# A change to a kernel

A Trainium2 kernel in Tile. Each change is traced through the code before it is run; then its result is given, and at the end why.

## The inputs

From the reference program:

~~~python
D_MODEL = 1024
BATCH = 1
SEQ = 512
DEPTH = 2
HEAD_DIM = 64
GROUP_HEADS = 4
GROUP_WIDTH = GROUP_HEADS * HEAD_DIM
N_GROUPS = 4
MIX_WIDTH = N_GROUPS * GROUP_WIDTH
BLOCK = 128
NEG_INF = -1e30
FOX_H = GROUP_HEADS
FOX_BIAS_INIT = 3.0
MLA_H = GROUP_HEADS
MLA_Q_RANK = D_MODEL // 4
MLA_KV_RANK = D_MODEL // 8
MLA_NOPE = HEAD_DIM
MLA_ROPE = HEAD_DIM // 2
MLA_V = HEAD_DIM
ROPE_THETA = 10000.0
SB_H = GROUP_HEADS
SWA_H = GROUP_HEADS
SWA_KV_H = 2
WINDOW = 128
D_FF = ((8 * D_MODEL + 767) // 768) * 256
ALPHA = (2.0 * DEPTH) ** 0.25
BETA = (8.0 * DEPTH) ** -0.25
SPLIT_SIZES = (
    FOX_H * HEAD_DIM, FOX_H * HEAD_DIM, FOX_H * HEAD_DIM, FOX_H,
    MLA_Q_RANK, MLA_KV_RANK, MLA_ROPE,
    SB_H * HEAD_DIM, SB_H * HEAD_DIM, SB_H * HEAD_DIM,
    SWA_H * HEAD_DIM, SWA_KV_H * HEAD_DIM, SWA_KV_H * HEAD_DIM,
)
IN_WIDTH = sum(SPLIT_SIZES)
ATT_HEADS = 8
ATT_KV_HEADS = 2
IDX_HEADS = 8
IDX_DIM = 64
TOPK_MAX = 256
Q_BLOCK = 128
RWKV_HEADS = 4
RWKV_HEAD = 64
def setup_inputs(seed=0):
    out = dict(first_inputs(seed))
    for name, value in second_inputs(seed + 1).items():
        if name != "x":
            out[name + "_2"] = value
    return out
def setup_inputs(seed=0):
    import zlib
    import numpy as np
    out = dict(_drawn_inputs(seed))
    spreads = {}
    factors = {'mla_g_q': 5.295,
     'mla_g_kv': 3.622,
     'swa_sinks': 3.17,
     'mix_g': 2.682,
     'att_q_norm_2': 8.0,
     'att_k_norm_2': 8.0,
     'rwkv_a0_2': 3.95,
     'rwkv_gn_w_2': 6.208,
     'rwkv_gn_b_2': 6.321,
     'rwkv_v0_2': 200.0,
     'rwkv_v_down_2': 64.0,
     'rwkv_v_up_2': 64.0,
     'gdn_o_norm_2': 5.386}
    for name, (base, spread) in spreads.items():
        noise = np.random.default_rng([zlib.crc32(name.encode()), seed]).standard_normal(out[name].shape)
        drawn = base * np.exp(spread * noise) if base else spread * noise
        out[name] = __import__('jax').numpy.asarray(drawn.astype(out[name].dtype))
    for name, factor in factors.items():
        out[name] = (out[name] * factor).astype(out[name].dtype)
    return out
~~~

## The kernel

This version passes the check below. Parts that the changes do not touch are left out, as marked.

~~~python
import math
from contextlib import ExitStack
import numpy as np
import concourse.bass as bass
import concourse.tile as tile
from concourse import mybir
F32 = mybir.dt.float32
F32R = mybir.dt.float32r
BF = mybir.dt.bfloat16
I32 = mybir.dt.int32
AF = mybir.ActivationFunctionType
OP = mybir.AluOpType
AX = mybir.AxisListType.X
PSUM = bass.MemoryType.PSUM
T = 512
D = 1024
KT = 8
F = 2816
FT = 22
# ... lines 20 to 23 left out
NWR = 3
NWS = 3
HEAD = 1
PRE1 = 3
PRE2 = 4
NPRE = 4
# ... lines 30 to 58 stand in the diff
    def __init__(self, tc, ctx):
        self.tc = tc
        self.nc = nc = tc.nc
        pool = lambda n, **k: ctx.enter_context(tc.tile_pool(name=n, bufs=1, **k))
# ... lines 63 to 68 left out
    def load_consts(self, cst, spec, base=False):
        if base:
            cs = self.cp.tile([128, cst.shape[1]], F32, name="cs0")
            self.c0 = {}
        else:
            cs = self.cp.tile([128, CSTW], F32, name=self.nm("cs"), tag="cst", bufs=1)[:, :cst.shape[1]]
        self.nc.sync.dma_start(cs, cst)
        out, o = dict(self.c0), 0
        for name, w in spec:
            out[name] = cs[:, o:o + w]
            o += w
        self.c = out
        if base:
            for i, n in enumerate((1024, 256, 128)):
                out["col%d" % n] = out["inv"][:, i + 1:i + 2]
            out["bd2"], out["bd64"] = out["inv"][:, 4:6], out["inv"][:, 6:8]
            self.c0, self.ident = out, out["ident"]
        return out
    def e(self, site):
        return self.nc.gpsimd if site in GP else self.nc.vector
# ... lines 89 to 93 left out
    def hit(self, key, n):
        self.hits[key] = self.hits.get(key, 0) + 1
        if self.hits[key] == n:
            self.done.add(key)
    def weave(self, streams, fill, ys):
# ... lines 99 to 101 left out
        while self.live or fill:
# ... lines 103 to 107 left out
            if s is None or s[0] > self.t:
# ... lines 109 to 111 left out
            assert s is not None, [s[0] for s in self.live + fill]
            self.t = max(self.t, s[0])
            y = next(s[1], None)
            if y is None:
# ... lines 116 to 129 left out
    def tr(self, out, src, ident=None):
        self.t += 0.21
        self.nc.tensor.transpose(out, src, self.ident if ident is None else ident)
    def S(self, name, dtype=F32, w=T):
        if w <= 128:
            t = self.sp.tile([128, 128], dtype, name=self.nm(name), tag="q", bufs=NQUART)
        elif w <= 256:
            t = self.sp.tile([128, 256], dtype, name=self.nm(name), tag="h", bufs=NHALF)
        else:
            t = self.sp.tile([128, SLOT], dtype, name=self.nm(name), tag="s", bufs=NSLOT)
        return t[:, :w]
    def P(self, name, tag="s", w=512):
        return self.pp.tile([128, 512], F32, name=self.nm(name), tag=tag, bufs={"s": 4, "o": 2, "d": 2}[tag])[:, :w]
# ... lines 143 to 151 left out
    def evac(self, ps, eng, scale=None, name="pe"):
        t = self.S(name, w=ps.shape[-1])
        if scale is not None:
            self.nc.scalar.activation(t, ps, AF.Copy, scale=scale)
        else:
            self.copy(eng, t, ps)
        return t
    def split(self, src, name, w=T, gain=None):
        nc = self.nc
        hi, lo = self.S(name + "h", F32R, w), self.S(name + "l", F32R, w)
        if gain is None:
            nc.scalar.copy(hi, src)
            nc.vector.tensor_sub(lo, src, hi.bitcast(F32))
        else:
            nc.scalar.activation(hi, src, AF.Copy, scale=gain)
            nc.vector.scalar_tensor_tensor(lo, src, gain, hi.bitcast(F32), op0=OP.mult, op1=OP.subtract)
        return hi, lo
    def weight(self, src, nk, m, name="w", eng=None, slots=False):
        nc = self.nc
        n = nk * m
        raw = self.wp.tile([128, 1024], F32, name=self.nm(name), tag="wr", bufs=NWR)[:, :n]
        nc.sync.dma_start(raw, src)
# ... lines 174 to 199 left out
    def tjob(self, src, nk, m, xs, fin, wait=None, name="pj"):
        def run(w):
            if wait:
                yield wait
# ... lines 204 to 235 left out
    def lead(self, srcs, nk, m, name):
        self.first = [self.weight(w, nk, m, name, None, True) for w in srcs]
# ... lines 238 to 240 left out
    def project(self, E, src, xd, parts, scale, st, mean, last, wgu):
# ... lines 242 to 251 left out
        for n in range(len(parts)):
# ... lines 253 to 260 left out
            yield from self.dense([self.tjob(w[j], len(ms), 128, ms, lambda ps, j=j: add(n, j, ps), None, "wo")
                                   for j in range(KT)])
    def gemm(self, acc, w, xs):
        for k, x in enumerate(xs):
            self.mm3(acc, w[k], x, k == 0, k == KT - 1)
    def gemmx(self, a, b, w, xs):
        for k, x in enumerate(xs):
            for acc, r in ((a, slice(0, 256)), (b, slice(256, 514))):
                self.mm3(acc, w[k], (x[0][:, r], x[1][:, r]), k == 0, k == KT - 1)
# ... lines 270 to 275 left out
    def spill(self, x):
        d = self.dp.tile([KT, 128, T], F32, name=self.nm("xd"), tag="xd", bufs=2)
        for j in range(KT):
            self.nc.sync.dma_start(d[j], x[j])
        return d
    def refill(self, d):
        x = []
        for j in range(KT):
# ... lines 284 to 287 left out
    def sums(self, st, x, j, mean=True):
        nc = self.nc
        S = lambda n: self.S(n, w=x.shape[-1])
        if j == 0:
            st["s"], st["q"] = (x if mean else None), S("sq")
            nc.scalar.activation(st["q"], x, AF.Square)
        else:
            if mean:
                if j == 1:
                    a = S("sx")
                    self.e("sx").tensor_add(a, st["s"], x)
                    st["s"] = a
                else:
                    (nc.vector if j == KT - 1 else self.e("sx")).tensor_add(st["s"], st["s"], x)
            sq = S("sqj")
            nc.scalar.activation(sq, x, AF.Square)
            nc.vector.tensor_add(st["q"], st["q"], sq)
    def colstats(self, st, mean, tag="d"):
        n = st["q"].shape[-1] // 128
        ps = self.P("cst", tag)
        for i in range(2 if mean else 1):
            for t in range(n):
                self.mm(ps[:, n * i + t:n * i + t + 1], st["qs"[i]][:, t * 128:t * 128 + 128], self.c["col1024"])
        return ps
    def rows(self, col, ps=None):
        n = col.shape[-1]
        ps = self.P("rowp")[:, :n * 128] if ps is None else ps
        for t in range(n):
            self.mm(ps[:, t * 128:t * 128 + 128], col[:, t:t + 1].to_broadcast([128, 128]), self.ident)
        return ps
    def hcol(self, sqs, col):
        ps = self.P("hc", w=8 * len(sqs))
        for i, sq in enumerate(sqs):
            for t in range(4):
                self.mm(ps[:, 8 * i + 2 * t:8 * i + 2 * t + 2], sq[:, t * 128:t * 128 + 128], col)
        return ps
    def hrows(self, m, i):
        ps = self.P("hr")
# ... lines 326 to 330 left out
    def rsqrt(self, y, a, scale=1.0):
# ... lines 332 to 340 left out
        if scale != 1.0:
            nc.vector.tensor_scalar(y, y, scale, None, op0=OP.mult)
    def rs_col(self, ps, eps, w):
        a, m = self.small("rsa", w), self.small("rsc", w)
        self.nc.vector.tensor_scalar(a, ps[:, :w], eps, None, op0=OP.add)
        self.rsqrt(m, a)
        return m
    def lngain(self, gcol, bcol, f=None):
        nc = self.nc
        out = self.mp.tile([128, KT, 4], F32R, name=self.nm("gb"), tag="gb", bufs=2)
        g = gcol
        for i, v in enumerate((gcol, bcol)):
            if f is not None:
                t = self.mp.tile([128, KT], F32, name=self.nm("gf"), tag="gf", bufs=2)
# ... lines 355 to 361 left out
    def presplit(self, x, j, gains):
        nc = self.nc
        g, gb = gains
        hi, lo = self.S("psh", F32R, 514), self.S("psl", F32R, 514)
        self.e("gb").tensor_copy(hi[:, 512:514], gb[:, j, 0:2])
        self.e("gb").tensor_copy(lo[:, 512:514], gb[:, j, 2:4])
        nc.scalar.activation(hi[:, 0:512], x, AF.Copy, scale=g[:, j:j + 1])
        nc.vector.scalar_tensor_tensor(lo[:, 0:512], x, g[:, j:j + 1], hi[:, 0:512].bitcast(F32), op0=OP.mult, op1=OP.subtract)
        return hi, lo
    def unfold(self, t, rows, m):
        nc = self.nc
        rs, nb = rows
        u = self.S("uf")
        nc.vector.tensor_mul(t, t, rs)
        nc.scalar.activation(u, nb, AF.Identity, bias=m[:, 1:2], scale=m[:, 0:1])
        nc.vector.tensor_add(t, t, u)
    def lnrows(self, st):
        nc = self.nc
        ps = self.colstats(st, True)
        m = self.small("lnm")
        t, mean = self.small("lnt", 4), self.small("lnu", 4)
        nc.vector.tensor_copy(mean, ps[:, 4:8])
        nc.vector.tensor_mul(t, mean, mean)
# ... lines 385 to 394 stand in the diff
        ts, out = [], []
        for i in range(KT + 2):
            if i < KT:
                t = self.S("lnt")
                nc.vector.tensor_mul(t, x[i], rs)
                (nc.vector if i % 3 == 2 else self.e("ln")).tensor_add(t, t, nb)
                ts.append(t)
            j = i - 1
            if 0 <= j < KT:
                af = dict(bias=bcol[:, j:j + 1], scale=gcol[:, j:j + 1])
                nc.scalar.activation(x[j], ts[j], AF.Identity, **af)
                if split:
# ... lines 407 to 410 left out
            if j >= 0:
                if split:
# ... lines 413 to 417 left out
    def gnorm(self, ts, n, gcols, name, out):
# ... lines 419 to 424 left out
        ps = self.P("nps", w=4)
        for t in range(4):
            for i, sq in enumerate(sqs):
                self.mm(ps[:, t:t + 1], sq[:, t * 128:t * 128 + 128], self.c["col%d" % n], i == 0, i == len(sqs) - 1)
        m = self.rs_col(ps, 1e-6, 4)
        yield 2.5
        r = self.rows(m)
        for i, t in enumerate(ts):
            nc.vector.scalar_tensor_tensor(t, t, gcols[:, i:i + 1], r, op0=OP.mult, op1=OP.mult)
            out.append(self.split(t, name))
        yield 2.0
    def gateup(self, wgu, f):
        return [self.weight(wgu[i, f], KT, 128, "gu"[i], None, f < SLOTF) for i in range(2)]
    def swiglu(self, xs, wgu, wdn, evac, stats, ahead, finish=None, npre=0):
        nc = self.nc
        ws, raw, h = dict(self.head), [], [None] * FT
        self.head = {}
        def get(f, n):
            for f2 in range(f, min(n, FT)):
# ... lines 444 to 468 stand in the diff
            s = self.S("silu")
# ... lines 470 to 506 stand in the diff
                if half and ahead and j == KT - 3:
                    ahead()
                acc = self.P("dn", "do"[j % 2])
                for a, b in ((0, 6), (6, HALF)):
# ... lines 511 to 513 left out
                evac(half, j, acc)
    def pair(self, wait, score, vget, bias, i, first, out, fin, sinks=None):
        nc = self.nc
        for w in wait:
# ... lines 518 to 520 left out
        ps, ms = [], []
        for h in range(2):
# ... lines 523 to 525 left out
            nc.vector.tensor_tensor_reduce(out=p, in0=s[:, :w], in1=bias(h, i, n), scale=1.0, scalar=3.0e38, op0=OP.add,
                                           op1=OP.min, accum_out=m[:, 0:1])
            if sinks is not None:
# ... lines 529 to 532 left out
        for h in range(2):
            m, p = ms[h], ps[h]
            if sinks is not None:
                nc.scalar.activation(m[:, 3:4], sinks[h], AF.Exp, bias=m[:, 0:1])
            nc.scalar.activation(p, p, AF.Exp, bias=m[:, 0:1], scale=-1.0, accum_out=m[:, 1:2])
        yield 2.0
        ds = []
        for h in range(2):
            m = ms[h]
            if sinks is not None:
# ... lines 543 to 545 left out
            if h < DGA:
                nc.scalar.activation(d, self.ident, AF.Copy, scale=m[:, 2:3])
# ... lines 548 to 552 left out
        for h in range(2):
            t = self.P("pt", w=w)
            for j in range(n):
                self.mm(t[:, j * 128:(j + 1) * 128], ps[h][:, j * 128:(j + 1) * 128], ds[h])
            pts.append(self.evac(t, "av"[h], name="pT"))
        yield 1.5
        o = self.P("ot", "o", w=128)
        for j in range(n):
            for h in range(2):
# ... lines 562 to 567 stand in the diff
        bt = lambda n, src, dt, w=128: (self.cp.tile([128, w], dt, name=n), src)
        self.identb, s0 = bt("identb", c["ident"], BF)
        self.maskb, s1 = bt("maskb", c["zmask"][:, 384:512], BF)
        self.smaskb, s2 = bt("smaskb", c["smask"], BF)
        self.ntri_r, s3 = bt("ntri_r", c["ntriS"], F32R)
        self.nones_r, s4 = bt("nones_r", c["inv"][:, 0:1].to_broadcast([128, 128]), F32R)
        for d, s in ((self.identb, s0), (self.maskb, s1), (self.smaskb, s2), (self.ntri_r, s3), (self.nones_r, s4)):
            nc.vector.tensor_copy(d, s)
    def block1(self, l, x, xs, pre, a):
        nc, c = self.nc, self.c
        self.done.clear()
        self.hits.clear()
# ... lines 580 to 584 left out
        w1 = a["w_in1"][l]
        E, done = {}, self.done
        def proj(i, name, eng, scale=None):
            def fin(ps):
                E[name] = self.evac(ps, eng, scale)
                done.add(name)
            return self.tjob(w1[i], KT, 128, lambda: xs, fin)
# ... lines 592 to 599 left out
        def uq_fin(h):
            def fin(ps):
                q = self.S("mq")
                nc.scalar.activation(q[0:64], ps[0:64], AF.Copy, scale=-(96.0 ** -0.5))
# ... lines 604 to 621 left out
        def kv_run(w):
            for t2 in range(2):
# ... lines 624 to 628 left out
                E["mv", t2] = self.evac(ps, "v")
                self.hit("mla", 10)
                yield 0
        def v_fin(t, ps):
            E["v", t] = self.evac(ps, "av"[t % 2])
            self.hit("v", 4)
        grp = {"v": self.kjobs(a["w_in1v"][l], 512, range(4), lambda: xs, v_fin),
# ... lines 636 to 638 left out
               "c": [self.tjob(w1[3], KT, 128, lambda: xs, misc_fin)],
# ... lines 640 to 642 left out
        jobs = [j for n in ORDER1 for j in grp.get(n, [])]
        st = {}
        E["parts"] = []
        def norm(names, n, gcols, key):
            for k in names:
                yield k
            out = []
            yield from self.gnorm([E[k] for k in names], n, gcols, "ns", out)
            E[key] = out
            done.add(key)
# ... lines 653 to 657 left out
        def mixt(g, j):
            E.setdefault(("mix", g), [None, None])
            if E["mix", g][j] is None:
                E["mix", g][j] = self.S("mix")
            return E["mix", g][j]
        def swa_prep():
# ... lines 664 to 668 left out
            E["wv"] = self.evac(ps, "a")
# ... lines 670 to 686 left out
        def fox_prep():
# ... lines 688 to 697 left out
            nc.scalar.activation(fe, fe, AF.Exp, scale=-1.0)
# ... lines 699 to 711 left out
            for h in range(4):
                ps = self.P("cbp")
                self.mm(ps, self.ident[0:4, h:h + 1].to_broadcast([4, 128]), crow[0:4])
                E["cb", h] = self.evac(ps, "av"[h % 2])
# ... lines 716 to 726 left out
        def sb(p):
# ... lines 728 to 732 left out
            for h, kt in hk:
# ... lines 734 to 736 left out
                z, e = self.S("sz", w=wd(kt)), self.S("se", w=wd(kt))
# ... lines 738 to 741 left out
            for u in hk:
                ex = nc.scalar.activation(zs[u][1], zs[u][1], AF.Exp, scale=-1.0)
# ... lines 744 to 748 left out
            for u in hk:
                z, e = zs[u]
                nc.vector.scalar_tensor_tensor(e, z, 0.0, e, op0=OP.max, op1=OP.add)
                self.e("se").tensor_mul(e[:, 0:128], e[:, 0:128], c["smul"])
                yield 0.7
                sps[u] = self.split(e, "sp", w=wd(u[1]))
# ... lines 755 to 778 left out
        if pre:
            raw = []
            def early(job, i):
                def run(w):
                    a, b = self.P("pjp", "d", 256), self.P("pjx", "s", 258)
                    self.gemmx(a, b, w, pre[0])
                    raw.append(self.unpack(a, b, "av"[i % 2], "pr") + (job[5],))
                    yield 0
                return job[:3] + (run, job[4])
            jobs[:NPRE] = [early(j, i) for i, j in enumerate(jobs[:NPRE])]
        feed = self.dense(jobs, 4, self.led())
        if pre:
# ... lines 791 to 797 stand in the diff
                        next(todo)
                    except StopIteration as e:
                        x, xs = e.value
                        break
            for t, m, fin in raw:
                self.unfold(t, rows, m)
                fin(t)
            xd = self.spill(x)
        else:
            xd = a["xT"]
# ... lines 808 to 812 left out
        self.weave([swa_prep(), fox_prep(), norm(("cq0", "cq1"), 256, vec[:, 40:42], "cqs"),
                    norm(("ckv",), 128, vec[:, 42:43], "ckvs"), *self.lanes([sb(0), sb(1)], LSB),
# ... lines 815 to 818 left out
        def finish(rows):
            return (yield from self.ln(x, rows, G(8), G(16), True)), None
        st2, xp2 = {}, []
        gains2 = self.lngain(G(24), G(32), self.vec2[:, 0:8] if l else None)
        def ev(half, j, acc):
            if half == 0:
                nc.vector.scalar_tensor_tensor(x[j], x[j], ALPHA, acc, op0=OP.mult, op1=OP.add)
            else:
                nc.vector.tensor_add(x[j], x[j], acc)
                xp2.append(self.presplit(x[j], j, gains2))
                self.sums(st2, x[j], j)
        def ahead():
# ... lines 831 to 839 stand in the diff
            st, out = {}, []
            def each(x, j):
# ... lines 842 to 857 stand in the diff
        def ev(half, j, acc):
            nc.vector.scalar_tensor_tensor(x[j], acc, 0.5, x[j], op0=OP.mult, op1=OP.add)
# ... lines 860 to 866 stand in the diff
        nc = self.nc
        self.load_consts(cst, C2_COLS)
        z = self.S("zero")
        nc.vector.memset(z, 0.0)
# ... lines 871 to 875 left out
    def diag16(self, X, n, Y):
# ... lines 877 to 881 left out
        N, Z, W = (self.S(n, w=256) for n in ("dgN", "dgZ", "dgW"))
# ... lines 883 to 885 left out
        self.e("dz").tensor_copy(Z, self.c["eye16"])
# ... lines 887 to 900 left out
    def merges(self, X, Y, RH, fin):
# ... lines 902 to 909 left out
        def tr(t, name, eng):
# ... lines 911 to 913 left out
            return self.evac(ps, eng, name=name)
        sl = lambda t: (lambda h: t[:, h * 128:h * 128 + 128])
        pt = self.P("iXT")
        for h in range(4):
            self.tr(pt[:, h * 128:h * 128 + 128], X[:, h * 128:h * 128 + 128])
        CT = self.S("iCT")
        mask = lambda b: c[f"m{b}"][:, None, :].to_broadcast([128, 4, 128])
        nc.vector.tensor_mul(v4(CT), v4(pt), mask(32))
        XT = self.evac(pt, "a", name="iXT")
        yield 0
        YT = tr(Y, "iYT", IYT)
        y = sl(Y)
        for b in (32, 64):
# ... lines 927 to 930 left out
            R = self.evac(mm(sl(CT), y, "iR"), "a", name="iR")
# ... lines 932 to 944 left out
        ps = self.P("iR2", w=256)
# ... lines 946 to 950 left out
        ps = self.P("iY3", w=256)
# ... lines 952 to 955 left out
        ps = self.P("uw").rearrange("p (q w e d) -> p q w e d", q=2, w=2, e=2)
# ... lines 957 to 978 left out
        ps = self.P("tk", w=len(srcs) * 256).rearrange("p (i q m) -> p i q m", i=len(srcs), q=2)
# ... lines 980 to 984 left out
    def step(self, ch, St, UW, kd, M, dst, qg, ediag, fscale, extra=None):
        nc, c = self.nc, self.c
        last = ch == 3
        S = St[0]
        s = slice(ch * 128, ch * 128 + 128)
        U, W = UW[:, 0:128], UW[:, 128:256]
        ps = self.P("efz", w=384)
        E = Fs = Z = None
# ... lines 993 to 1011 left out
                    self.e("E").tensor_add(E, E, c["ident"])
# ... lines 1013 to 1036 left out
    def rwkv(self, l, vec, E):
        nc, c = self.nc, self.c
        V = lambda n: vec[:, V2[n][0]:V2[n][1]]
# ... lines 1040 to 1046 left out
        def shift(i):
            pt = E.pop(f"r{i}")
# ... lines 1049 to 1054 left out
        wl = shift(0)
# ... lines 1056 to 1106 left out
            self.e("ro").tensor_mul(eI[p], r[p], eI[p])
# ... lines 1108 to 1116 left out
            self.e("rk").tensor_mul(k[p], k[p], f)
# ... lines 1118 to 1121 left out
        al, be, ka, ro = eE, ta, eN, eI
# ... lines 1123 to 1125 left out
            self.e("be").tensor_mul(be[p], kk[p], ta[p])
# ... lines 1127 to 1191 left out
        for p in range(2):
            ps = self.P("gup")
            self.mm(ps, lora[64:128, p * 128:p * 128 + 128], wl[64:128])
            gg.append(self.evac(ps, "a", name="gg"))
            rk = self.S("rk")
            nc.vector.scalar_tensor_tensor(rk, r[p], V("rk")[:, p:p + 1], k[p], op0=OP.mult, op1=OP.mult)
            yield 1.0
            ps = self.P("bon")
            self.mm(ps, c["bd"], rk)
# ... lines 1201 to 1203 left out
        for p in range(2):
            self.spawn(self.rwkv_out(p, E, V, be, ka, ro, UWs, BKs, Vts, pc, gg[p], bon[p]))
    def rwkv_inv(self, X, RHs, UWs):
# ... lines 1207 to 1215 left out
        self.spawn(*self.lanes([self.merges(X[b], Y[b], RHs.pop(b), fin(b)) for b in (0, 2, 1, 3)], LM))
    def rwkv_out(self, p, E, V, be, ka, ro, UWs, BKs, Vts, pc, gg, bon):
# ... lines 1218 to 1220 left out
        for cp in range(2):
# ... lines 1222 to 1224 left out
            self.gram(p, cp, (be, ka), (ro, ro), ((v3(Mrb), c["tri"]), (v3(Mrk), c["tri"])))
            yield 1.5
            for q in range(2):
                ch = 2 * cp + q
                g = lambda M: (lambda e: M[:, (2 * q + e) * 128:(2 * q + e) * 128 + 128])
                yield from self.step(ch, St, UWs[b][:, q * 256:q * 256 + 256], BKs[b][:, q * 128:q * 128 + 128], g(Mrb),
                                     ro[p], ro[p], None, pc[:, p * 4 + ch:p * 4 + ch + 1] if ch < 3 else None,
# ... lines 1232 to 1234 left out
        ps = self.P("gnm")
        self.mm(ps, c["bdm"], ro[p])
        d, sq = self.S("gnd"), self.S("gsq")
        nc.vector.tensor_sub(d, ro[p], ps)
        nc.scalar.activation(sq, d, AF.Square)
        yield 2.0
        m = self.rs_col(self.hcol([sq], c["bd64"]), 64e-5, 8)
# ... lines 1242 to 1246 left out
        E["mix"][4 + p] = self.split(d, "mx")
# ... lines 1248 to 1250 left out
    def gdn(self, l, vec, E):
        nc, c = self.nc, self.c
        V = lambda n: vec[:, V2[n][0]:V2[n][1]]
        hw = self.mp.tile([128, 24], F32, name=self.nm("hw"), tag="hw", bufs=1)
        nc.vector.tensor_scalar(hw, V("conv"), 0.5, None, op0=OP.mult)
# ... lines 1256 to 1259 left out
        nc.scalar.activation(t16(bt), ba[:, :, 0:4], AF.Tanh, scale=0.5)
# ... lines 1261 to 1264 left out
        nc.scalar.activation(e, e, AF.Exp, scale=-1.0)
# ... lines 1266 to 1272 left out
        ps = self.P("gc")
        self.mm(ps[:, 0:16], c["tri"], gl)
        ngc = self.small("ngc")
        nc.vector.tensor_scalar(ngc, ps[:, 0:16], -1.0, None, op0=OP.mult)
        def conv(i):
            pt = E.pop(f"g{i}")
            y, t = self.S("cv"), self.S("ct")
            nc.scalar.activation(y, pt[:, 0:512], AF.Copy, scale=hw[:, 4 * i:4 * i + 1])
            yield 1.0
            e = nc.gpsimd if i in CVP else nc.vector
            for j in range(1, 4):
                e.scalar_tensor_tensor(y, pt[:, j:j + 512], hw[:, 4 * i + j:4 * i + j + 1], y, op0=OP.mult, op1=OP.add)
            yield 2.2
            nc.scalar.activation(t, y, AF.Tanh)
            yield 1.0
            nc.vector.scalar_tensor_tensor(y, t, 1.0, y, op0=OP.add, op1=OP.mult)
            qkv.append(y)
        qkv, sqs = [], []
        for i in range(4):
# ... lines 1292 to 1295 left out
        ps = self.hcol(sqs, c["bd2"])
        ms = []
        for g in range(2):
            ms.append(self.rs_col(ps[:, 16 * g:16 * g + 16], 1e-6, 16))
# ... lines 1300 to 1311 left out
        kb, kg, kd, vb, qg = ([None, None] for _ in range(5))
        egl = self.small("egl")
        for p in range(2):
# ... lines 1315 to 1326 left out
            for ch in range(4):
                sl = slice(ch * 128, ch * 128 + 128)
                nc.scalar.activation(ed[:, sl], pg[:, sl], AF.Exp, scale=-1.0, bias=gl_c[:, ch:ch + 1])
            kb[p], kg[p], kd[p], vb[p], qg[p] = self.S("kb"), self.S("kg"), ed, v[p], eg
# ... lines 1331 to 1334 left out
            self.e("kd").tensor_mul(kd[p], k[p], ed)
            self.e("qg").tensor_mul(qg[p], q[p], eg)
# ... lines 1337 to 1354 left out
        for p in range(2):
            for cp in range(2):
# ... lines 1357 to 1360 left out
                ps = self.tokmajor((kd,), p, cp)
# ... lines 1362 to 1379 left out
        for p in range(2):
            self.spawn(self.gdn_out(p, E, V, k, q, qg, UWs, KDs, egl, decay))
        self.spawn(*self.lanes([self.merges(X[b], Y[b], RHs.pop(b), fin(b)) for b in (0, 2, 1, 3)], LM))
    def gdn_out(self, p, E, V, k, q, qg, UWs, KDs, egl, decay):
# ... lines 1384 to 1386 left out
        for cp in range(2):
# ... lines 1388 to 1394 left out
            for q_ in range(2):
                ch = 2 * cp + q_
                yield from self.step(ch, St, UWs[b][:, q_ * 256:q_ * 256 + 256], KDs[b][:, q_ * 128:q_ * 128 + 128],
                                     lambda e: Mt[:, (2 * q_ + e) * 128:(2 * q_ + e) * 128 + 128], qg[p], qg[p],
# ... lines 1399 to 1401 left out
        o, z = qg[p], E[f"z{p}"]
# ... lines 1403 to 1405 left out
        nc.scalar.activation(th, z, AF.Tanh, scale=0.5)
        nc.vector.scalar_tensor_tensor(th, th, 1.0, z, op0=OP.add, op1=OP.mult)
        yield 1.5
        m = self.rs_col(self.hcol([sq], c["bd64"]), 1e-6, 8)
        yield 2.5
        rr = self.hrows(m, 0)
        nc.vector.scalar_tensor_tensor(o, o, V("on"), rr, op0=OP.mult, op1=OP.mult)
        nc.vector.scalar_tensor_tensor(o, th, 0.5, o, op0=OP.mult, op1=OP.mult)
        E["mix"][6 + p] = self.split(o, "mx")
# ... lines 1415 to 1428 left out
    def headnorm(self, x, nh, scale):
# ... lines 1430 to 1436 left out
        self.rsqrt(r, m, scale)
# ... lines 1438 to 1457 left out
    def dsa_keys(self, vec, E):
        nc, c = self.nc, self.c
        V = lambda n: vec[:, V2[n][0]:V2[n][1]]
# ... lines 1461 to 1463 left out
        for n in ("qn", "kn"):
# ... lines 1465 to 1468 left out
            self.e("tab").tensor_mul(cv, self.cosT, bc(g))
            self.e("tab").tensor_mul(sv[:, :, 0:32], self.sinT[:, :, 0:32], bc(g[:, 32:64]))
            self.e("tab").tensor_mul(sv[:, :, 32:64], self.sinT[:, :, 32:64], bc(g[:, 0:32]))
            self.tabs[n] = (cv, sv)
        K = [[self.S("kst", F32R) for _ in range(3)] for _ in range(2)]
        self.kst = K
# ... lines 1475 to 1477 left out
        for t in range(4):
# ... lines 1479 to 1485 left out
            self.rope(bt[:, 256:320], self.cosT[:, t], self.sinT[:, t], 1, ko[:, 128:192], "rkt")
            kn = self.headnorm(bt[:, 0:128], 2, 1.0)
            yield 2.0
            self.rope(bt[:, 0:128], self.tabs["kn"][0][:, t], self.tabs["kn"][1][:, t], 2, ko[:, 0:128], "rkk")
# ... lines 1490 to 1492 left out
            hh, ll = self.S("khh", F32R, 384), self.S("kll", F32R, 384)
            h4, l4 = (a.rearrange("p (h w d) -> p h w d", h=3, w=2) for a in (hh, ll))
# ... lines 1495 to 1498 left out
            for i, src in enumerate((hh, ll)):
# ... lines 1500 to 1502 left out
                for h in range(3):
                    self.copy("av"[i], K[i][h][:, t * 128:t * 128 + 128], ps[:, h * 128:h * 128 + 128])
# ... lines 1505 to 1509 left out
    def dsa_index(self, i, E):
# ... lines 1511 to 1514 left out
        qo = self.S("qio")
        self.rope(E.pop(f"i{i}"), self.cosT[:, i], self.sinT[:, i], 8, qo, "rqi")
        yield 2.5
        qs = []
        yield from self.stacked(qo, "qi", qs)
        acc, acc2 = self.S("isc", w=n), self.S("isp", w=n)
        for h in range(8):
# ... lines 1522 to 1526 left out
            else:
                rl = self.S("irl", w=n)
                nc.scalar.activation(rl, ps[:, :n], AF.Relu)
                if h - 1 in ISP:
# ... lines 1531 to 1537 stand in the diff
        if ISP:
            nc.vector.tensor_add(acc, acc, acc2)
        nc.vector.tensor_sub(acc[:, n - 128:n], acc[:, n - 128:n], c["zmask"][:, 384:512])
        E["sel"][i] = acc
        self.done.add(f"sc{i}")
    def topk(self, E):
        nc = self.nc
        for i in range(1, 4):
            yield f"sc{i}"
            acc = E["sel"][i]
            for rd in range(16):
# ... lines 1549 to 1551 left out
                yield TOPK * (i + 1)
            nc.vector.tensor_scalar(acc, acc, -1.5 * BIG, BIG, op0=OP.is_gt, op1=OP.mult)
            self.done.add(f"sel{i}")
    def dsa_query(self, i, E):
# ... lines 1556 to 1560 left out
        qo = self.S("qo")
        self.rope(qt, self.tabs["qn"][0][:, i], self.tabs["qn"][1][:, i], 8, qo, "rqq")
        yield 3.0
        qov = qo.rearrange("p (h d) -> p h d", h=8)
        self.e("qo").tensor_mul(qov, qov, qn[:, :, None].to_broadcast([128, 8, 64]))
        yield 1.5
        E["qs", i] = []
        yield from self.stacked(qo, "qq", E["qs", i])
        self.done.add(f"qs{i}")
    def dsa_pair(self, i, j, E):
# ... lines 1571 to 1573 left out
        if E["ao", j] is None:
# ... lines 1575 to 1580 left out
    def dsa_out(self, j, E):
        yield f"ao{j}"
        yield 1.0
        E["mix"][j] = self.split(E["ao", j], "mx")
        E["ao", j] = None
        if None not in E["mix"][0:4]:
            self.part(E, "a")
        yield 0
# ... lines 1589 to 1598 stand in the diff
        def proj(i, pad, name):
            def fin(ps):
# ... lines 1601 to 1613 stand in the diff
        grp = {"r": [[proj(i, 1, f"r{i}")] for i in range(7)], "g": [[proj(7 + i, 3, f"g{i}")] for i in range(6)],
               "z": [[proj(13 + i, 0, f"z{i}")] for i in range(2)], "b": B("b", a["w_b2"][l], 336),
               "i": B("i", a["w_i2"][l], 512), "q": B("q", a["w_q2"][l], 512)}
        jobs = [j for n in ORDER for g_ in grp[n] for j in g_]
        st2, xs2 = {}, []
        g = vec[:, V2["fn1"][0]:V2["fn1"][1]]
        def last(x, j):
            xs2.append(self.split(x, "xs", gain=g[:, j:j + 1]))
# ... lines 1622 to 1625 left out
        self.done.clear()
        self.hits.clear()
# ... lines 1628 to 1633 left out
    def layer2(self, l, x, xs, st, pre, a):
# ... lines 1635 to 1639 left out
        V = lambda n: vec[:, V2[n][0]:V2[n][1]]
        gu, dn = a["w_gu2"][l], a["w_dn2"][l]
        src, m = (a["w_b2"][l], 336) if ORDER[0] == "b" else (a["w_in2"][l], 128)
        if pre:
            xs, st, pre = pre
        xs, st = self.ffn(x, xs, st, gu[0], dn[0], V("mn"),
                          lambda: self.lead(src[:LEAD], KT if m == 128 else 2, m, "pj"), pre)
        if l == 0:
            self.setup2(a["cst2"])
        x, xs, st = self.mixer(l, x, xs, st, vec, a)
        if l == 0:
            self.fn0 = self.cp.tile([128, KT], F32, name="fn0")
            nc.sync.dma_start(self.fn0, a["vec2"][1][:, 0:KT])
        xs, st = self.ffn(x, xs, st, gu[1], dn[1], None if l else self.fn0, None if l else lambda: self.heads(a["w_gu2"][1, 0]))
        return x, xs, st
# ... lines 1655 to 1657 left out
C0_COLS = (("ident", 128), ("inv", 8))
# ... lines 1659 to 1687 left out
def pack_t(w, nk):
    K, N = w.shape
    return np.ascontiguousarray(w.reshape(nk, 128, N // 128, 128).transpose(2, 1, 0, 3)).reshape(N // 128, 128, nk * 128)
def pack_dn(w):
    return np.ascontiguousarray(w.reshape(2, HALF, 128, KT, 128).transpose(0, 3, 2, 1, 4)).reshape(2, KT, 128, HALF * 128)
def cols(v):
    return np.ascontiguousarray(v.reshape(-1, 128).T)
def pack1(inp):
# ... lines 1696 to 1703 left out
    for l in range(L):
# ... lines 1705 to 1714 left out
        tl.append(pack_t(big, KT))
        vv = np.concatenate([w[:, fv:fv + 256], w[:, sv:sv + 256]], 1)
        vl.append(vv.reshape(4, 2, 128, 512).transpose(0, 2, 1, 3).reshape(4, 128, 1024))
    o["w_in1"] = np.stack(tl)
# ... lines 1719 to 1731 left out
    o["w_o1"] = np.stack([pack_t(inp["w_o"][l][perm], KT) for l in range(L)])
    o["w_gu1"] = np.stack([np.stack([pack_t(inp["w_gate"][l], KT), pack_t(inp["w_up"][l], KT)]) for l in range(L)])
# ... lines 1734 to 1746 left out
    o["xT"] = np.ascontiguousarray(inp["x"][0].T).reshape(KT, 128, T)
# ... lines 1748 to 1782 left out
for _n, _w in (("fn0", 8), ("fn1", 8), ("mn", 8), ("mu", 7), ("a0", 2), ("kk", 2), ("ka", 2), ("rk", 2), ("gnw", 2),
# ... lines 1784 to 1789 left out
def pack2(inp):
# ... lines 1791 to 1795 left out
    q, k, v, qi, ki, wi, r, rk, rv, wd, ad, gd, dq, dk, dv, dz, db, da, end = offs
# ... lines 1797 to 1800 left out
    for l in range(L):
        w = g("w_in")[l]
        big = np.concatenate([w[:, wd:wd + 128], w[:, r:r + 768], w[:, dq:dq + 1024]], 1)
        tl.append(pack_t(big, KT))
# ... lines 1805 to 1809 left out
    o["w_o2"] = np.stack([pack_t(g("w_out")[l][perm], KT) for l in range(L)])
    o["w_gu2"] = np.stack([np.stack([np.stack([pack_t(g("ffn_w_gate")[l, s], KT), pack_t(g("ffn_w_up")[l, s], KT)])
# ... lines 1812 to 1814 left out
    for l in range(L):
# ... lines 1816 to 1825 left out
        put("rk", cols(g("rwkv_r_k")[l].reshape(256)))
        put("conv", g("gdn_conv")[l].reshape(4, 6, 128).transpose(2, 1, 0).reshape(128, 24))
        put("on", np.tile(g("gdn_o_norm")[l], 2)[:, None])
# ... lines 1829 to 1844 left out
    return o
_INS = ["cst0", "cst1", "cst2", "xT", "w_in1", "w_in1v", "w_uq", "w_ukv_k", "w_ukv_v", "w_o1", "w_gu1", "w_dn1", "vec1",
        "w_in2", "w_q2", "w_b2", "w_i2", "w_o2", "w_gu2", "w_dn2", "vec2"]
def body(tc, a, out):
# ... lines 1849 to 1860 stand in the diff
        xs = None
        for l in range(2):
            x, xs, st = K.layer2(l, x, xs, st, pre, a)
            pre = None
        for k in range(KT):
            nc.sync.dma_start(out[k], x[k])
def kernel(**inputs):
# ... lines 1868 to 1871 left out
    packed = dict(cst0=make_consts0(), cst1=make_consts(), cst2=make_consts2(), **pack1(inp), **pack2(inp))
# ... lines 1873 to 1878 left out
    out = nc.dram_tensor("out_0_dram", (KT, 128, T), F32, kind="ExternalOutput").ap()
# ... lines 1880 to 1884 left out
~~~

## The check

Each version is built for the chip and then run in the instruction-level simulator with its race detector on. The run must end, and the outputs must be finite and agree with the reference within bounds. A version can fail by a data race, a semaphore race, a deadlock, NaN or inf, wrong values, a read of memory that it has not written, or a refusal by the build. The simulator fills memory that was never written with NaN and refuses most reads of bytes that still belong to an earlier tile. Tile gives a tile its slot at its first write; tiles of one tag take their slots in the order in which the code first writes them, while other ready work may be reordered; a deadlock over slots is found when the kernel is built. The race detector takes semaphore waits and drains, with what follows from them, as order. Queue order serves between TensorE's matmuls and transposes, except in the row-tile case below; on another engine it does not order a compute instruction's write after an earlier compute instruction's read, whatever the distance. It also counts as data races, when nothing orders them, two engines on one PSUM bank and 32-partition quadrant, reads included; two matmuls from different row tiles of one tiling mode into one bank and quadrant; and two Pool instructions in which different Q7 cores both read or both write the same 16 partitions, the cores being counted from each operand's start partition. A wait on an engine's compute instruction covers its earlier compute instructions. Most reads of SBUF or PSUM bytes last written under another tensor's name are refused, padding included.

## Change 1, to the kernel above

~~~diff
--- before.py
+++ after.py
@@ -30,29 +30,29 @@
 NFIN = 1
 LEAD = 2
 LOOK = 2
-MID = 1
+MID = 0
 FIN = 0
 LSTEP = 3
 NSTEP = 4
 SLOTF = 1
 PROJ1 = dict(w=(12, 13, 14, 15), s=(8, 10), S=(9, 11), a=(0, 1), b=(2,), f=(4, 6), F=(5, 7))
-TOPK = 0.4
+TOPK = 0.3
 AHEAD = 3
 LOP = 2
-GP = ()
+GP = ('dz', 'kd', 'qg', 'qo', 'rk', 'rkk', 'rkt', 'ro', 'rqi', 'rqq', 'tab', 'wl', 'sx', 'ln', 'se')
 YS1 = 1.0
 YS2 = 1.0
 L1 = 3
 L2 = 3
-LM = 4
+LM = 3
 LSB = 1
 ORDER1 = "wbafcsvFSku"
-ORDER = "brigqz"
+ORDER = 'brigqz'
 NSLOT = 65
-DGA = 1
-IYT = "a"
-CVP = ()
-ISP = ()
+DGA = 0
+IYT = 'a'
+CVP = (3, 5)
+ISP = (0,2,4)
 NHALF = 13
 NQUART = 14
 class Ctx:
@@ -385,10 +385,11 @@
         nc.vector.scalar_tensor_tensor(t, ps[:, 0:4], 1e-5, t, op0=OP.add, op1=OP.subtract)
         self.rsqrt(m[:, 0:4], t)
         nc.vector.scalar_tensor_tensor(m[:, 4:8], mean, -1.0, m[:, 0:4], op0=OP.mult, op1=OP.mult)
+        yield
         rs, nb = (self.S(n) for n in ("lnr", "lnb"))
         for o, i in ((rs, 0), (nb, 4)):
             nc.scalar.copy(o, self.rows(m[:, i:i + 4], self.P("rowp", "o")))
-        return rs, nb
+        yield rs, nb
     def ln(self, x, rows, gcol, bcol, split, each=None):
         nc = self.nc
         rs, nb = rows
@@ -444,25 +445,26 @@
                 if f2 not in ws:
                     ws[f2] = self.gateup(wgu, f2)
             return ws.pop(f)
+        rows, ticks, wait = None, 0, []
+        def tick():
+            nonlocal rows, ticks
+            ticks += 1
+            if stats and ticks in (MID + 1, MID + 2):
+                rows = next(stats)
         def products(f, xs):
             w = get(f, f + 1)
             gu = [self.P("gup", "s") for _ in range(2)]
             for i in range(2):
                 self.gemm(gu[i], w[i], xs)
-                if f == 0 and i == MID:
-                    norm()
+                tick()
             return gu
-        def norm():
-            nonlocal stats
-            stats = stats()
         def early(f, xs):
             w = get(f, f + LOOK)
             a, out = self.P("gup", "s"), []
             for i in range(2):
                 b = self.P("gux", "do"[i])[:, 0:258]
                 self.gemmx(a[:, i * 256:i * 256 + 256], b, w[i], xs)
-                if f == 0 and i == MID:
-                    norm()
+                tick()
                 out.append(self.unpack(a[:, i * 256:i * 256 + 256], b, "av"[i], "gu"[i] + "r"))
             return out
         def hidden(f, g, u):
@@ -470,37 +472,40 @@
             if stats is None:
                 nc.scalar.activation(s, g, AF.Silu)
             else:
-                nc.vector.tensor_mul(s, g, stats)
+                nc.vector.tensor_mul(s, g, rows)
                 nc.scalar.activation(s, s, AF.Silu)
             hh = self.S("hh")
             nc.vector.tensor_mul(hh, u, s)
             if stats is not None:
-                self.e("hh").tensor_mul(hh, hh, stats)
+                self.e("hh").tensor_mul(hh, hh, rows)
             h[f] = self.split(hh, "h")
         for f in range(npre):
             raw.append(early(f, xs))
-            if f == 0:
-                rows = stats
-                todo = finish(rows)
-            for i in range(100 if f == npre - 1 else 0 if f < FIN else LSTEP):
+            if f == 1:
+                lnr = rows
+                todo = finish(lnr)
+            for i in range(100 if f == npre - 1 else 0 if f < max(FIN, 1) else LSTEP):
                 try:
                     next(todo)
                 except StopIteration as e:
-                    xn, stats = e.value
+                    xs, stats = e.value
+                    ticks = 0
                     break
-        if npre:
-            xs = xn
-            if stats is not None:
-                norm()
         n = len(raw)
         for half in range(2):
             for f in range(half * HALF, half * HALF + HALF):
-                if f >= n:
-                    hidden(f, *products(f, xs))
-                if raw and f >= n:
+                if f < n:
+                    continue
+                wait.append((f, *products(f, xs)))
+                if stats and ticks < MID + 2:
+                    continue
+                for w in wait:
+                    hidden(*w)
+                wait.clear()
+                if raw:
                     gu = raw.pop(0)
                     for t, m in gu:
-                        self.unfold(t, rows, m)
+                        self.unfold(t, lnr, m)
                     hidden(n - len(raw) - 1, gu[0][0], gu[1][0])
             o = half * HALF
             for j in range(KT):
@@ -562,6 +567,17 @@
                 self.mm(o[64 * h:64 * h + 64], vget(h, first + j), pts[h][:, j * 128:(j + 1) * 128], j == 0, j == n - 1)
         nc.scalar.copy(out, o)
         fin()
+    def lead1(self, a, l):
+        self.lead([a["w_in1"][l][i] for n in ORDER1 for i in PROJ1.get(n, ())][:LEAD], KT, 128, "pj")
+    def start(self, a):
+        x = [self.S("x") for k in range(KT)]
+        self.lead1(a, 0)
+        for k in range(KT):
+            self.nc.sync.dma_start(x[k], a["xT"][k])
+        xs = [self.split(t, "xs") for t in x]
+        self.load_consts(a["cst0"], C0_COLS, True)
+        self.setup1(a["cst1"])
+        return x, xs
     def setup1(self, cst):
         nc = self.nc
         c = self.load_consts(cst, C1_COLS)
@@ -791,7 +807,11 @@
             for i in range(NPRE):
                 next(feed)
                 if i == 0:
-                    rows = self.lnrows(pre[1])
+                    steps = self.lnrows(pre[1])
+                    next(steps)
+                    continue
+                if i == 1:
+                    rows = next(steps)
                     todo = pre[2](rows)
                 for _ in range(100 if i == NPRE - 1 else 0 if i < NFIN else NSTEP):
                     try:
@@ -831,9 +851,9 @@
             if l:
                 self.heads(a["w_gu2"][0, 0])
             else:
-                self.lead([a["w_in1"][1][i] for n in ORDER1 for i in PROJ1.get(n, ())][:LEAD], KT, 128, "pj")
+                self.lead1(a, 1)
         self.swiglu(xp, a["w_gu1"][l], a["w_dn1"][l], ev,
-                    lambda: self.lnrows(st), ahead, finish, PRE1)
+                    self.lnrows(st), ahead, finish, PRE1)
         def finish2(rows):
             if l == 0:
                 return x, (yield from self.ln(x, rows, G(24), G(32), True))
@@ -842,16 +862,12 @@
                 self.sums(st, x, j, False)
                 out.append(self.split(x, "xs", gain=self.vec2[:, j:j + 1]))
             yield from self.ln(x, rows, G(24), G(32), False, each)
-            return out, lambda: self.rms(x, st)[0]
+            return out, self.rms(st)
         return x, (xp2, st2, finish2)
-    def rms(self, x, st=None, tag="d"):
-        if st is None:
-            st = {}
-            for j in range(KT):
-                self.sums(st, x[j], j, mean=False)
-        ps = self.colstats(st, False, tag)
-        col = self.rs_col(ps, 1e-6, 4)
-        return self.evac(self.rows(col), "a", name="rs"), col
+    def rms(self, st, tag="d", rtag="o"):
+        col = self.rs_col(self.colstats(st, False, tag), 1e-6, 4)
+        yield col
+        yield self.evac(self.rows(col, self.P("rowp", rtag)), "a", name="rs")
     def ffn(self, x, xs, st, wgu, wdn, gnext, ahead, finish=None):
         nc = self.nc
         st2, xs2 = {}, []
@@ -860,7 +876,7 @@
             if half == 1 and gnext is not None:
                 xs2.append(self.split(x[j], "xs", gain=gnext[:, j:j + 1]))
                 self.sums(st2, x[j], j, mean=False)
-        stats = (lambda: self.lnrows(st)) if finish else (lambda: self.rms(x, st)[0])
+        stats = self.lnrows(st) if finish else self.rms(st)
         self.swiglu(xs, wgu, wdn, ev, stats, ahead, finish, PRE2 if finish else 0)
         return xs2, st2
     def setup2(self, cst):
@@ -1531,7 +1547,8 @@
                     if h - 1 == ISP[0]:
                         nc.gpsimd.tensor_scalar(acc2, rl, w, None, op0=OP.mult)
                     else:
-                        nc.gpsimd.scalar_tensor_tensor(acc2, rl, w, acc2, op0=OP.mult, op1=OP.add)
+                        nc.gpsimd.tensor_scalar(rl, rl, w, None, op0=OP.mult)
+                        nc.gpsimd.tensor_add(acc2, acc2, rl)
                 else:
                     nc.vector.scalar_tensor_tensor(acc, rl, w, acc, op0=OP.mult, op1=OP.add)
             yield 0.8
@@ -1589,10 +1606,11 @@
     def mixer(self, l, x, xs, st, vec, a):
         nc, c = self.nc, self.c
         norm = []
-        def rms():
-            if not norm:
-                norm.extend(self.rms(x, st, "s"))
-            return norm
+        steps = self.rms(st, "s", "s")
+        def rms(i):
+            while len(norm) <= i:
+                norm.append(next(steps))
+            return norm[i]
         xd = self.spill(x)
         w = a["w_in2"][l]
         E = {"mix": [None] * 8, "parts": [], "sel": [c["zmask"][:, 384:512], None, None, None], **{("ao", j): None for j in range(4)}}
@@ -1601,13 +1619,13 @@
                 t = self.S("pe", w=512 + pad)
                 if pad:
                     nc.gpsimd.memset(t[:, 0:pad], 0.0)
-                nc.vector.tensor_mul(t[:, pad:pad + 512], ps, rms()[0])
+                nc.vector.tensor_mul(t[:, pad:pad + 512], ps, rms(1))
                 E[name] = t
                 self.done.add(name)
             return self.tjob(w[i], KT, 128, xs, fin)
         def tok(src, ncol, tiles, name):
             def fin(t, ps):
-                E[f"{name}{t}"] = self.evac(ps, "a", rms()[1][:, t:t + 1], "tpe")
+                E[f"{name}{t}"] = self.evac(ps, "a", rms(0)[:, t:t + 1], "tpe")
                 self.done.add(f"{name}{t}")
             return self.kjobs(src, ncol, tiles, xs, fin)
         B = lambda n, src, k: [tok(src, k, (1, 2, 3) if n == "i" else range(4), n)]
@@ -1849,12 +1867,7 @@
     nc = tc.nc
     with ExitStack() as ctx:
         K = Ctx(tc, ctx)
-        x = [K.S("x") for k in range(KT)]
-        for k in range(KT):
-            nc.sync.dma_start(x[k], a["xT"][k])
-        K.load_consts(a["cst0"], C0_COLS, True)
-        K.setup1(a["cst1"])
-        xs = [K.split(t, "xs") for t in x]
+        x, xs = K.start(a)
         pre = st = None
         for l in range(2):
             x, pre = K.block1(l, x, xs, pre, a)
~~~

### Trace

1. Hunks in order.
 - Knobs: MID 1→0, TOPK, LM and DGA lowered. GP goes from empty to fifteen sites, CVP to `(3, 5)`, ISP to `(0,2,4)`.
 - `lnrows` becomes a generator with two yields.
 - `swiglu`: `tick` replaces `norm`, and a `wait` list and `lnr` appear.
 - `lead1` and `start` are new.
 - `block1` splits its row step over i=0 and i=1.
 - `rms` becomes a generator, with tags `d`/`o`, or `s`/`s` in the mixer.
 - `ffn` passes generators.
 - `dsa_index` splits one Pool `scalar_tensor_tensor` into `tensor_scalar` and `tensor_add`.
 - The mixer asks for `rms(0)` or `rms(1)`; `body` calls `start`.

2. Does `swiglu` with npre=3 (`block1`) ever use `rows` too early? `early(0)` calls `tick()` after i=0: ticks=1, in (1, 2), so `next(stats)` runs `colstats` up to the bare `yield` and rows=None. After i=1, ticks=2 and rows=(rs, nb). At f=0 the inner range is `0 if f < max(FIN, 1)`, so `todo` is not touched. At f=1 ticks reach 4 with no effect, `lnr = rows`, `todo = finish(lnr)`, and three steps run. At f=2 the range is 100 and StopIteration gives `xs, stats = e.value`, with stats None. `ln` runs `range(KT + 2)`, ten rounds, and its yields stand in left-out lines. Unless it yields fewer than three times, it ends at f=2, so `early(2)` has already used the old `xs`.

3. The main loop after that: f=0..2 continue; f=3 appends to `wait`. `stats and ...` is None, so `hidden(3, ...)` runs with the plain Silu branch, then `raw.pop(0)` unfolds with `lnr` and `hidden(0)` follows. f=4 and f=5 do the same for 1 and 2. The half-0 part of `h` is full before the first down product, because f=3..10 and the three from `raw` cover half 0. At f=21 `wait` is cleared again. No entry is lost.

4. With npre=4 (`ffn` after `block1`), `finish2` for l=1 returns `out, self.rms(st)`. ticks is reset to 0 and stats is a fresh generator. `products(4)`: the first tick gives rows=col, the second gives the evacuated row tile. ticks=2 is not below MID+2=2, so `hidden(4)` reads the row tile. Later ticks are 3, 4 and so on, with no further `next`, so the generator is not run past its second yield. With npre=0, `products(0)` behaves the same. `st` is a dict filled by `each` before the generator first runs.

5. PSUM tags in `early(0)`: i=0 takes `d`; tick 1's `colstats` takes the second `d` slot. i=1 takes `o`; tick 2 writes two `rowp` tiles in `o`, while the unpack of the i=1 tile is written after the tick. Can the second `rowp` block for ever? `bufs` is 2. The first `rowp` is released by `nc.scalar.copy(o, ...)`, and the unpack of `b` needs nothing from `rowp`, so either release can come as ready work. In `products`, `gup` holds two of four `s` slots while `rms` uses `d` and `o`; no cycle forms.

6. `block1` with pre: i=0 runs `next(steps)` and continues, i=1 sets `rows` and `todo`, and i=2, 3 step on. NPRE=4 and NFIN=1, so i=0 stepped nothing before either. `rows` exists when `self.unfold(t, rows, m)` runs.

7. Mixer: ORDER starts with `b`, so `tok` calls `rms(0)`, which takes an `s` tile for `colstats`. The first `r` projection calls `rms(1)` while its own `ps` holds one `d` slot. Can `rowp` be starved? Its reader is the evacuation in the same call, and other `s` tiles have readers that do not depend on the row tile. How many accumulators `kjobs` holds is left out. The old code took both tiles at the first `fin`, so the new demand at that point is smaller. `norm[i]` is filled in order, col then row.

8. `start`: `lead1(a, 0)` runs before constants exist. `lead` calls `weight`, whose printed head only issues a DMA into `wr`; the rest is left out. `split` with gain None uses only `nc.scalar.copy` and `tensor_sub`. The list gives w_in1 blocks 12 and 13, which are the first jobs under ORDER1 `w`. `led()` is left out, but l=1 uses the same list. The `x` DMAs precede the splits that read them, so no tile is read unwritten.

9. GP sites: does any Pool operand lie in PSUM? `ln` adds `nb`, an `S` tile. `sx` adds SBUF tiles. `se` multiplies `e` by `smul`. `tab`, `qo`, `kd`, `qg`, `ro`, `rk` and `dz` name SBUF tiles or constants. The rope sites take evacuated or popped SBUF tiles and free-dimension slices. The Trainium skill says GpSimd cannot touch PSUM; the printed operands keep to that. Printed ones start at partition 0, so core k serves the same 16 partitions in each. The `wl` operation stands in left-out lines, so its start partition cannot be judged.

10. Cross-engine order: in `sums` the Pool adds into `st["s"]` in place, and at j=7 `nc.vector` takes over. `ln` alternates Vector and Pool on `t`. Each is a tile access with semaphores from the tracker.

11. ISP: h=1 (h-1=0) initialises `acc2` with `tensor_scalar`; h=3 and h=5 scale `rl` in place, then add it to `acc2`. The product and sum match the fused form up to rounding. `rl` has its own `S` tile, and ScalarE's Relu writes it first. `tensor_add(acc, acc, acc2)` on Vector follows all three.

12. CVP: `e = nc.gpsimd if i in CVP` now issues `e.scalar_tensor_tensor(y, pt[:, j:j + 512], hw[...], y, ...)` for i=3 and 5, three taps each. `pt` is 515 columns wide, so j=3 reads 3..514, in range. `pt`, `hw` and `y` are SBUF and start at partition 0. Is the operation itself legal on Pool? Step 11 removed exactly this call from another Pool site, which hints at a refusal or merely at cost. The Trainium skill does not say, and no printed line refuses it. This stays open.

13. Weighing: control flow, tags and lifetimes close in steps 2 to 8. The riskiest new access is the Pool convolution of step 12. Its bytes are sound by `y, t = self.S("cv"), self.S("ct")` and the ScalarE write before it, while its legality rests on the builder. A refusal there would be the first fault met; behind it stands a Pool core conflict at the unseen `wl` line. On the printed lines alone the version is expected to pass, with a refusal as the main rival.

Verdict before the run: it passes the check (chance of passing: 54 in 100).

### Result

The version was refused by the build.

~~~text
ValueError: I-16088: Engine Pool is invalid for TensorScalarPtr instruction. Must be DVE. A scalar_tensor_tensor runs only on the Vector engine (DVE), and the compiler refuses the program. Use nc.vector.scalar_tensor_tensor
  line 1646, in mixer: self.weave([sel0(), self.rwkv(l, vec, E), self.dsa_keys(vec, E), *self.lanes([self.dsa_index(i, E) for i in range(1, 4)], 1), self.topk(E),
  line 114, in weave: y = next(s[1], None)
  line 1309, in gdn: yield from conv(i)
  line 1300, in conv: e.scalar_tensor_tensor(y, pt[:, j:j + 512], hw[:, 4 * i + j:4 * i + j + 1], y, op0=OP.mult, op1=OP.add)
~~~

## Trying a fix

Step 12 left this call open: `I-16088` refuses `scalar_tensor_tensor` on Pool. Lines 1300 and 1309 are `conv`, reached through 114 and 1646. `CVP = (3, 5)` set it off. Pool needs separate multiply and add, as `ISP` has; `t` can hold products until Tanh. No other printed Pool call repeats it.

~~~diff
--- before.py
+++ after.py
@@ -1296,7 +1296,11 @@
             nc.scalar.activation(y, pt[:, 0:512], AF.Copy, scale=hw[:, 4 * i:4 * i + 1])
             yield 1.0
-            e = nc.gpsimd if i in CVP else nc.vector
             for j in range(1, 4):
-                e.scalar_tensor_tensor(y, pt[:, j:j + 512], hw[:, 4 * i + j:4 * i + j + 1], y, op0=OP.mult, op1=OP.add)
+                tap = hw[:, 4 * i + j:4 * i + j + 1]
+                if i in CVP:
+                    nc.gpsimd.tensor_scalar(t, pt[:, j:j + 512], tap, None, op0=OP.mult)
+                    nc.gpsimd.tensor_add(y, y, t)
+                else:
+                    nc.vector.scalar_tensor_tensor(y, pt[:, j:j + 512], tap, y, op0=OP.mult, op1=OP.add)
             yield 2.2
             nc.scalar.activation(t, y, AF.Tanh)
~~~

Blocks 3 and 5 stay on Pool with three multiplies and three adds each, which compute the same taps up to rounding. `t` is 512 wide and is overwritten by Tanh after its last product is read. Its slot of the 65 is taken before the second yield instead of after it, a small deadlock risk. A left-out Pool site such as `wl`, or slot pressure from `acc2`, may be a hidden second fault; a pass is still more likely. Chance of passing: 66 in 100.

The patched version passed the check.

The pass confirms that the build accepts conv blocks 3 and 5 on Pool with separate multiply and add, and that slots and ordering hold; the patched version was not run on a chip. It cures the fault for the check and keeps `CVP` and `ISP` as the change set them. It gives up the fused call on these two blocks: six Pool calls become twelve in each run of `gdn`, and `t` takes its slot earlier. "Lines 1300 and 1309 are `conv`" is half right: 1309 is the call in `gdn`.

## Why change 1 failed

The deciding rule is that `scalar_tensor_tensor` runs only on the Vector engine, whatever its operands. It comes from the message, so the slices, widths and writers of `y`, `pt` and `hw` play no part. The same call stood in the starting kernel, where `CVP = ()` made `e` always `nc.vector`, so the Pool form was never built.

On a chip. The build refuses this version, so no program exists and nothing reaches a chip.

The trace in hindsight. Step 12 reached the right line and asked the right question, then left it open, and step 13 forecast a pass. Step 12 named the decisive hint but gave it too little weight: in `dsa_index` the diff replaces the same kind of Pool call by a `tensor_scalar` and a `tensor_add`, exactly when `ISP` stops being empty. The rewrite comes just as that Pool path is first built, so a refusal was the stronger reading than cost. The starting kernel gave no evidence of legality, since `CVP` and `ISP` were both `()` and neither Pool call was ever built.

Step 11 checked the new Pool `tensor_scalar` for values only, not for engine legality. The patched version keeps `ISP = (0,2,4)` and passes, so the build accepts that form.

Step 13's second suspicion, a Pool core conflict at `wl`, does not show: the patched version keeps `'wl'` in `GP` and passes.

To carry over. When a knob that was empty in the passing kernel starts sending work to another engine, check that the engine accepts each operation on the newly live path. If the same diff rewrites that very operation for that engine elsewhere, treat the remaining call as probably refused.
